# A change to a kernel

A Trainium2 kernel in raw Bass. Each change is traced through the code before it is run; then its result is given, and at the end why.

## The inputs

From the reference program:

~~~python
D_MODEL = 1024
BATCH = 1
SEQ = 1024
DEPTH = 1
DEC_BATCH = 1
DEC_SEQ = 64
PAST_LEN = 2048
CHUNK = 64
D_SSM = 512
SSM_GROUP = 16
N_GROUPS = D_SSM // SSM_GROUP
N_STATE = 64
N_HEADS = 8
N_KV_HEADS = 2
HEAD_DIM = 64
D_ATTN = N_HEADS * HEAD_DIM
KV_GROUP = N_HEADS // N_KV_HEADS
ROPE_DIM = HEAD_DIM // 4
ROPE_THETA = 500000.0
IDX_HEADS = 8
IDX_DIM = 64
TOPK_KEYS = 256
Q_BLOCK = 64
N_EXPERTS = 64
MOE_TOPK = 6
D_EXPERT = 256
D_SHARED = 256
ROUTED_SCALE = 2.5
MOE_BLOCK = 128
LN_EPS = 1e-5
ALPHA = (2 * DEPTH) ** 0.25
BETA = (8 * DEPTH) ** -0.25
IN_WIDTHS = (D_SSM, D_ATTN, N_KV_HEADS * HEAD_DIM, N_KV_HEADS * HEAD_DIM,
             IDX_HEADS * IDX_DIM, IDX_DIM, IDX_HEADS, 2 * D_MODEL)
IN_SPLITS = tuple(int(s) for s in np.cumsum(IN_WIDTHS)[:-1])
D_IN = sum(IN_WIDTHS)
kernel_name = "hybrid_s5_dsa_moe_stream_step"
~~~

The reference program's inputs, by name, type and shape:

~~~text
x_prompt: float32 [1, 1024, 1024]
x_sample: float32 [1, 64, 1024]
cache_k: float32 [1, 1, 2048, 2, 64]
cache_v: float32 [1, 1, 2048, 2, 64]
cache_idx_k: float32 [1, 1, 2048, 64]
state_ssm_re: float32 [1, 1, 32, 64]
state_ssm_im: float32 [1, 1, 32, 64]
w_in: float32 [1, 1024, 3912]
ssm_a_re: float32 [1, 32, 64]
ssm_a_im: float32 [1, 32, 64]
ssm_log_dt: float32 [1, 32]
ssm_b_re: float32 [1, 32, 64, 16]
ssm_b_im: float32 [1, 32, 64, 16]
ssm_c_re: float32 [1, 32, 16, 64]
ssm_c_im: float32 [1, 32, 16, 64]
ssm_d: float32 [1, 512]
w_glu: float32 [1, 512, 2048]
w_attn_proj: float32 [1, 512, 1024]
w_out: float32 [1, 1024, 1024]
ln1_g: float32 [1, 1024]
ln1_b: float32 [1, 1024]
w_router: float32 [1, 1024, 64]
router_bias: float32 [1, 64]
w_exp_gu: float32 [1, 64, 1024, 512]
w_exp_down: float32 [1, 64, 256, 1024]
w_sh_gu: float32 [1, 1024, 512]
w_sh_down: float32 [1, 256, 1024]
ln2_g: float32 [1, 1024]
ln2_b: float32 [1, 1024]
~~~

## The kernel

This version passes the check below. Parts that the changes do not touch are left out, as marked.

~~~python
from contextlib import ExitStack
import numpy as np
import concourse.bass as bass
from concourse import mybir
F32, F16, U8, I32, U32 = mybir.dt.float32, mybir.dt.float16, mybir.dt.uint8, mybir.dt.int32, mybir.dt.uint32
ALU, ACT, AX = mybir.AluOpType, mybir.ActivationFunctionType, mybir.AxisListType
P = 128
DM = 1024
SEQ, DEC, PAST = 1024, 64, 2048
T = SEQ + DEC
NT = 9
DK = DM // P
HD, NH, NKV = 64, 8, 2
# ... lines 14 to 36 left out
def keys(i):
    return (0, P * (i + 1)) if i < NT - 1 else (SEQ, PAST + DEC)
def split(n, m):
    return [(a, min(m, n - a)) for a in range(0, n, m)]
MASK_AT = [sum(keys(j)[1] for j in range(i)) for i in range(NT)]
MASK_W = sum(keys(j)[1] for j in range(NT))
TOK_CHUNKS = [(0, 384), (384, 384), (768, 320)]
CHOOSING = list(range(2, NT))
SELECT = 49064
class Banks:
    def __init__(self):
        self.fills, self.turn, self.at, self.counts, self.reader = [0] * 8, {}, {}, {}, [None] * 8
    def take(self, key, reader, pool, n, value, signals):
        t = (self.turn.get(pool, 0) + n - 1) // n * n % len(pool)
        self.turn[pool] = t + n
        first = pool[t]
        before = [self.reader[b] for b in range(first, first + n)]
        self.at[key] = (first, self.fills[first:first + n])
        if value is None:
            value = self.counts[reader] = self.counts.get(reader, 0) + 1
        for b in range(first, first + n):
            self.reader[b] = (reader, value)
            self.fills[b] += signals
        return first, before
def layer_program(nc, a, out):
    banks = Banks()
    with ExitStack() as ctx:
# ... lines 64 to 73 left out
        psum = ctx.enter_context(nc.psum_tensor("psum", [P, 8, 512], F32))
        arena = sb("arena", [P, 49792])
        def at(off, *shape):
            n = int(np.prod(shape))
            v = arena[:, off:off + n]
            if len(shape) == 1:
                return v
            names = "abcde"[:len(shape)]
            return v.rearrange(f"p ({' '.join(names)}) -> p {' '.join(names)}",
                               **{c: s for c, s in zip(names[1:], shape[1:])})
        xT = at(0, DK, T)
        x1T = xT
# ... lines 86 to 88 left out
        g1 = at(15424, DK, T)
# ... lines 90 to 104 left out
        iqT = at(37600, 4, T - 2 * P)
# ... lines 106 to 112 left out
        yT = at(41120, 4, T)
# ... lines 114 to 117 left out
        qT = at(41088, 4, T)
# ... lines 119 to 122 left out
        ckd = at(46976, 4, 256)
        pr = [at(34816 + 2 * SEQ * j, 2, SEQ) for j in range(3)]
        pr_s = [at(8704, 2, PAST + DEC), at(34816, 2, PAST + DEC)]
        pT = at(33600, 2, 512)
# ... lines 127 to 135 stand in the diff
        ln1 = at(44032, 2, DM)
        w_sg = at(8704, DK, 2 * DE)
        w_sd = at(32320, 2, DM)
        w_r = at(12800, DK, NE)
# ... lines 140 to 174 left out
        best = sb("best", [P, 8])
# ... lines 176 to 208 left out
        def s(name):
            if name not in S:
                S[name] = sem(name)
            return S[name]
        def bank(key, j=0):
            f, c = banks.at[key]
            return psum[:, f + j, :]
        def quad(key, n=P):
            return bank(key)[:, 0:4 * P].rearrange("p (q n) -> p q n", q=4)[:, :, 0:n]
        def await_bank(eng, key, j=0):
            f, c = banks.at[key]
            eng.wait_ge(full[f + j], c[j] + 1)
        def take_turned_probs(eng, move, n, q):
            i, _ = ATT[n]
            r, gq = rows(i), group_no[n, q]
            g0, gn = key_groups(i)[q]
# ... lines 225 to 227 left out
            await_bank(eng, ("p", n, q))
            move(pT[0:w, gq % 2, :].rearrange("p (c n) -> p c n", c=4)[:, 0:2 * gn, 0:r],
                 quad(("p", n, q), r)[0:w, 0:2 * gn, :]).then_inc(s(moved[n, q][0]), 1)
        block = ctx.enter_context(nc.Block())
        planned_in = lambda i: range(max(0, 11 * (i - 3)), max(0, min(NT * MK, 11 * (i - 2))))
        score_keys = lambda i: [(i, a0, n0) for a0, n0 in split(keys(i)[1], 512)]
        X_PARTS = ((0, 1), (1, 2), (2, 5), (5, NT - 1), (NT - 1, NT))
        x_part = lambda i: next(f"x_loaded{a0}" for a0, a1 in X_PARTS if a0 <= i < a1)
        ATT = [(i, hp_) for i in range(NT) for hp_ in range(NH // 2)]
        key_tiles = lambda i: split(keys(i)[1], P)
        key_groups = lambda i: split(len(key_tiles(i)), 2)
        group_no = {}
        for n, (i, _) in enumerate(ATT):
# ... lines 241 to 250 stand in the diff
            moved[n, q] = (name, 1 + sum(v[0] == name for v in moved.values()))
        def ahead(n):
            return n - 2 if ATT[n][0] < NT - 1 else n - 1
        def probs_at(n):
            return pr[n % 3] if ATT[n][0] < NT - 1 else pr_s[n % 2]
        score_no = {}
        for i in CHOOSING:
            for _, c0, w in score_keys(i):
# ... lines 259 to 261 left out
        def _(pe):
            def claim(key, reader, value=None, pool=tuple(range(8)), n=1, signals=1):
                first, before = banks.take(key, reader, pool, n, value, signals)
                for name, v in {b for b in before if b}:
                    pe.wait_ge(s(name), v)
                return first
            def filled(ins, key, j=0):
                ins.then_inc(full[banks.at[key][0] + j], 1)
            mm, tr = pe.matmul, pe.transpose
            pe.wait_ge(s("constants"), 9)
            for i in range(NT):
                r = rows(i)
                pe.wait_ge(s(x_part(i)), 16)
                for half in range(2):
                    b = claim(("x", i, half), "xT_ready")
# ... lines 277 to 279 left out
                    filled(last, ("x", i, half))
            pe.wait_ge(s("param_rows"), 1)
            b = claim("par", "par_ready")
            filled(tr(psum[:, b, 0:80], pst[0:80, :], ident[0:80, 0:80]), "par")
            pe.wait_ge(s("xT_ready"), 2 * NT)
            pe.wait_ge(s("w_u_loaded"), 16)
            for t in range(BL):
                if t == 4:
                    pe.wait_ge(s("c_loaded"), 16 * 32)
                    b = claim("c", "c_turned")
                    for n in range(4):
                        last = tr(psum[:, b, n * P:(n + 1) * P], cst[:, n // 2, n % 2, :], ident[:])
                    filled(last, "c")
                b = claim(("u", t), "u2_ready")
                for k in range(DK):
                    last = mm(psum[:, b, :], xT[:, k, t:SEQ:BL], w_u[:, k, :], start=k == 0, stop=k == DK - 1)
                filled(last, ("u", t))
            b = claim("u_s", "u64_ready")
            for k in range(DK):
                last = mm(psum[0:DEC, b, :], xT[:, k, SEQ:T], w_u[:, k, :], start=k == 0, stop=k == DK - 1)
            filled(last, "u_s")
            pe.wait_ge(s("u2_ready"), BL)
            for q4 in range(8):
                b = claim(("ut", q4), "uT_ready")
# ... lines 304 to 306 left out
                filled(last, ("ut", q4))
            pe.wait_ge(s("u2s_ready"), 16 * NJS)
            b = claim("uts", "uT_ready")
# ... lines 310 to 312 left out
            filled(last, "uts")
            pe.wait_ge(s("s5_operators"), 2)
            for q4 in range(8):
                b = claim(("bt", q4), "bopT_ready")
# ... lines 317 to 320 left out
                filled(last, ("bt", q4))
# ... lines 322 to 332 left out
            for q4 in range(4):
                for e in range(2):
                    claim(("k", q4, e), "k_ready")
                for q in range(4):
                    for e in range(2):
                        b, _ = banks.at["k", q4, e]
# ... lines 339 to 395 left out
            for sample in (1, 0):
                r, j0 = (NJS, NJ + 1) if sample else (NJ, 0)
                o = lambda gp, e: psum[0:r, banks.at["y", sample, gp // 4, e][0], gp % 4 * P:(gp % 4 + 1) * P]
                for gp in range(GP):
                    for e in range(2):
                        if gp % 4 == 0:
                            claim(("y", sample, gp // 4, e), "y2s_ready" if sample else "y_ready")
                        mm(o(gp, e), uT[:, 2 * gp + e, j0:j0 + r], m_op[:, 2 * gp + e, :], start=gp % 4 == 0,
                           stop=False)
                pe.wait_ge(s("state_ready"), 2 - sample)
                for gp in range(GP):
                    for part_ in range(2):
                        for e in range(2):
                            last = mm(o(gp, e), hp[e * 64:(e + 1) * 64, j0:j0 + r, part_, gp],
                                      ca[e * 64:(e + 1) * 64, part_, gp, 1:9, :].rearrange("p t c -> p (t c)"),
                                      start=False, stop=gp % 4 == 3 and part_ == 1)
                            if gp % 4 == 3 and part_ == 1:
                                filled(last, ("y", sample, gp // 4, e))
            pe.wait_ge(s("y_ready"), 8)
            b = claim("hst", "states_ready")
            for q in range(4):
                last = tr(psum[0:GP, b, q * P:(q + 1) * P], hp[:, (NJ, HC - 1)[q // 2], q % 2, :], ident[:])
            filled(last, "hst")
            for t in range(BL):
                b = claim(("yt", t), "yT_ready")
                for q in range(4):
                    last = tr(psum[:, b, q * P:(q + 1) * P], y2[:, t, q * P:(q + 1) * P], ident[:])
                filled(last, ("yt", t))
            pe.wait_ge(s("y64_ready"), 16 * NJS)
            b = claim("yts", "yT_ready")
            for q in range(4):
                last = tr(psum[:, b, q * DEC:(q + 1) * DEC], y64[0:DEC, q * P:(q + 1) * P], ident[0:DEC, 0:DEC])
            filled(last, "yts")
            for d in range(DK):
                pe.wait_ge(s(f"wgs_loaded{d % 2}"), 48 * (d // 2 + 1))
                for c, (t0, n) in enumerate(TOK_CHUNKS):
                    for key, w0, src, nk in (("gs", 0, xT, DK), ("glu", 12, yT, 4), ("val", 8, yT, 4)):
                        if key == "glu" and d == 0 and c == 0:
                            pe.wait_ge(s("yT_ready"), 9)
                        b = claim((key, d, c), "val_used" if key == "val" else "sg_ready")
                        for k in range(nk):
                            last = mm(psum[:, b, 0:n], wgs[:, d % 2, w0 + k, :], src[:, k, t0:t0 + n],
                                      start=k == 0, stop=k == nk - 1)
                        filled(last, (key, d, c))
            def z_qkv(i):
# ... lines 441 to 443 left out
                for key, c0, n in (("q", 0, 512), ("kv", 512, 256)):
                    b = claim((key, i), "zq_ready", i + 1)
                    for k in range(DK):
                        last = mm(psum[0:r, b, 0:n], xT[:, k, tok(i)], w_q[:, k, c0:c0 + n],
                                  start=k == 0, stop=k == DK - 1)
                    filled(last, (key, i))
            def turn_qkv(i):
                r = rows(i)
                pe.wait_ge(s("zq_roped"), i + 1)
                b = claim(("qT", i), "qT_ready")
                for q in range(4):
                    last = tr(psum[:, b, q * P:q * P + r], zq[0:r, i % 2, q * P:(q + 1) * P], ident[0:r, 0:r])
                filled(last, ("qT", i))
                b = claim(("kT", i), "qT_ready")
                for q in range(2):
                    last = tr(psum[:, b, q * P:q * P + r], kdup[0:r, i % 2, q * P:(q + 1) * P], ident[0:r, 0:r])
                filled(last, ("kT", i))
            def turn_cached(j):
                pe.wait_ge(s(f"ck_loaded{j % 4}"), 32 * (j // 4 + 1))
                b = claim(("ck", j), "ckT_ready")
                for q in range(2):
                    last = tr(psum[:, b, q * P:(q + 1) * P], ckd[:, j % 4, q * P:(q + 1) * P], ident[:])
                filled(last, ("ck", j))
            for i in range(NT):
                z_qkv(i)
                if i > 0:
                    turn_qkv(i - 1)
# ... lines 471 to 477 stand in the diff
                if n == 0:
                    pe.wait_ge(s("qT_ready"), 2 * NT)
                    pe.wait_ge(s("ckT_ready"), 16)
                    pe.wait_ge(s("cv_loaded"), 16)
                for c0, m in split(keys(i)[1], 512):
                    for e in range(2):
                        b = claim(("l", n, c0, e), "masked", pool=LOGITS)
                        k0 = keys(i)[0] + c0
                        filled(mm(psum[0:r, b, 0:m], qT[e * 64:(e + 1) * 64, hp_, tok(i)],
                                  kT[e * 64:(e + 1) * 64, hp_ // 2, k0:k0 + m], start=True, stop=True),
                               ("l", n, c0, e))
            def turn_probs(n, q):
                i, _ = ATT[n]
# ... lines 491 to 493 left out
                b = claim(("p", n, q), moved[n, q][0], pool=TURNED)
                g0, gn = key_groups(i)[q]
# ... lines 496 to 500 left out
                filled(last, ("p", n, q))
            def values(n, q):
                i, hp_ = ATT[n]
                r, nk = rows(i), keys(i)[1]
                if n % 2 == 0 and q == 0:
                    claim(("o", n // 2), "aT_ready", pool=OUTS)
                b = banks.at[("o", n // 2)][0]
                gq = group_no[n, q]
                g0, gn = key_groups(i)[q]
                name, value = moved[n, q]
                pe.wait_ge(s(name), value)
                for c in range(gn):
                    k0, w = key_tiles(i)[g0 + c]
                    v0 = k0 // P + (8 if i == NT - 1 else 0)
                    for e in range(2):
                        o = psum[e * 64:(e + 1) * 64, b, (n % 2) * P:(n % 2) * P + r]
                        last = mm(o, v_tm[0:w, v0, (hp_ // 2) * HD:(hp_ // 2 + 1) * HD],
                                  pT[0:w, gq % 2, (2 * c + e) * P:(2 * c + e) * P + r],
                                  start=k0 == 0, stop=k0 + w == nk)
                last.then_inc(s("pT_used"), 1)
            def sums(n):
                r, b = rows(ATT[n][0]), banks.at[("o", n // 2)][0]
                pe.wait_ge(s("rinv_ready"), n + 1)
                for e in range(2):
                    last = mm(psum[e * 64:(e + 1) * 64, b, (2 + n % 2) * P:(2 + n % 2) * P + r],
                              rinv[0:r, n % 4, e:e + 1].broadcast_to([r, HD]), ident[0:r, 0:r],
                              start=True, stop=True)
                if n % 2:
                    filled(last, ("o", n // 2))
            def attend(ns):
# ... lines 531 to 542 stand in the diff
                            sums(n - 2)
# ... lines 544 to 566 stand in the diff
                claim(("wo", i), "res_ready", n=2, pool=SIX)
                for j in range(2):
                    for k in range(DK):
                        last = mm(psum[0:r, banks.at[("wo", i)][0] + j, :], g1[:, k, tok(i)],
                                  w_o[:, k, j * 512:(j + 1) * 512], start=k == 0, stop=k == DK - 1)
                    filled(last, ("wo", i), j)
            def turn_x1(i):
                r = rows(i)
                pe.wait_ge(s("x1_ready"), i + 1)
                for half in range(2):
                    b = claim(("x1", i, half), "x1T_ready", pool=SIX)
                    for q in range(4):
                        last = tr(psum[:, b, q * P:q * P + r], x1[0:r, i, 4 * half + q::DK], ident[0:r, 0:r])
                    filled(last, ("x1", i, half))
            def project_x1(i, key, w, n, reader):
                r = rows(i)
                b = claim((key, i), reader, pool=SIX)
                for k in range(DK):
                    last = mm(psum[0:r, b, 0:n], x1T[:, k, tok(i)], w[:, k, :], start=k == 0, stop=k == DK - 1)
                filled(last, (key, i))
            def rank(i):
                r = rows(i)
                pe.wait_ge(s("sel_ready"), i + 1)
                b = claim(("rk", i), "rk_ready", pool=SIX)
                if i > 0:
                    pe.wait_ge(s("cum_ready"), i)
                    mm(psum[0:r, b, 0:NE], ones[:, 0:r], cum[:], start=True, stop=False)
                filled(mm(psum[0:r, b, 0:NE], tri[0:r, 0:r], sel[0:r, i % 2, :], start=i == 0, stop=True), ("rk", i))
            def turn_hidden(i):
                r = rows(i)
                pe.wait_ge(s("hsh_ready"), i + 1)
                b = claim(("ht", i), "hshT_ready", pool=SIX)
                for k in range(2):
                    last = tr(psum[:, b, k * P:k * P + r], hsh[0:r, i % 2, k::2], ident[0:r, 0:r])
                filled(last, ("ht", i))
            def shared_down(i):
                r = rows(i)
                pe.wait_ge(s("hshT_ready"), i + 1)
                claim(("sd", i), "base_ready", n=2, pool=SIX)
                for j in range(2):
                    for k in range(2):
                        last = mm(psum[0:r, banks.at[("sd", i)][0] + j, :], hshT[:, i % 2, k * P:k * P + r],
                                  w_sd[:, k, j * 512:(j + 1) * 512], start=k == 0, stop=k == 1)
                    filled(last, ("sd", i), j)
            pe.wait_ge(s("mixed_ready"), DK * 3)
            pe.wait_ge(s("w_o_loaded"), 16)
            def shared_up(i):
                b = claim(("sg", i), "hsh_ready", pool=(6 + i,) if i < 2 else SIX)
                for k in range(DK):
                    last = mm(psum[0:rows(i), b, 0:2 * DE], x1T[:, k, tok(i)], w_sg[:, k, :],
                              start=k == 0, stop=k == DK - 1)
                filled(last, ("sg", i))
# ... lines 619 to 698 left out
        def _(sp):
            def ld(dst, src, name, small=False):
                sp.dma_start(dst, src, allow_slow_non_contiguous=small).then_inc(s(name), 16)
# ... lines 702 to 721 left out
            for q, name in enumerate(("ssm_b_re", "ssm_b_im")):
                ld(braw[:, q, :, :], a[name][0].rearrange("(q e) n c -> (e n) q c", e=2), "b_loaded")
            for q, name in enumerate(("ssm_c_re", "ssm_c_im")):
# ... lines 725 to 754 left out
            for q, key in enumerate(("hre_p", "him_p")):
                ld(out[key][0, 0].rearrange("(q e) n -> q (e n)", e=2), hst[0:16, q, :], "h_stored")
            for q, key in enumerate(("hre_s", "him_s")):
                ld(out[key][0, 0].rearrange("(q e) n -> q (e n)", e=2), hst[0:16, 2 + q, :], "h_stored")
            def load_wgs(d):
                if d >= 2:
                    await_bank(sp, ("val", d - 2, 2))
# ... lines 762 to 774 left out
            sp.wait_ge(s("acc_cleared"), 16 * 4)
            def load_cached(j):
                if j >= 4:
                    await_bank(sp, ("ck", j - 4))
# ... lines 779 to 783 left out
            for i in range(NT):
# ... lines 785 to 788 left out
                sp.wait_ge(s("zq_roped"), i + 1)
                kd, vd = (out["k_p"][0, 0, tok(i)], out["v_p"][0, 0, tok(i)]) if i < NT - 1 else \
                    (out["k_s"][0, 0], out["v_s"][0, 0])
                ld(kd.rearrange("t h d -> t (h d)"), zq[0:r, i % 2, 512:640], f"k_stored{i % 2}")
# ... lines 793 to 817 stand in the diff
                    sp.wait_ge(s("normed"), i - 1)
                src = a["x_prompt"][0, tok(i), :] if i < NT - 1 else a["x_sample"][0]
                ld(xre[0:rows(i), i % 2, :], src, f"xre_loaded{i % 2}")
            sp.wait_ge(s("mixed_ready"), 3 * DK)
            load_xre(0)
            load_xre(1)
            for q, name in enumerate(("ln1_g", "ln1_b")):
# ... lines 825 to 864 left out
            for q, name in enumerate(("ln2_g", "ln2_b")):
# ... lines 866 to 876 left out
            sp.wait_ge(s("k_stored0"), 16 * 5)
            sp.wait_ge(s("k_stored1"), 16 * 4)
            sp.wait_ge(s("ik_stored0"), 16 * 5)
            sp.wait_ge(s("ik_stored1"), 16 * 4)
            sp.wait_ge(s("h_stored"), 64)
        @block.gpsimd
        def _(pool):
            steps = [0]
            def step(ins):
                steps[0] += 1
                ins.then_inc(pool_step, 1)
                pool.wait_ge(pool_step, steps[0])
# ... lines 889 to 902 left out
            pool.iota(dump[:], [[0, 1]], base=T + 1, channel_multiplier=1,
# ... lines 904 to 919 left out
            def rotate(z, r, i, h0, nh):
# ... lines 921 to 925 left out
                for q, (x, w) in enumerate(((lo, cos), (hi, sin), (lo, sin), (hi, cos))):
                    steps[0] += 1
                    tt(tmp[q], x, w, ALU.mult).then_inc(pool_step, 1)
                pool.wait_ge(pool_step, steps[0])
                steps[0] += 1
# ... lines 931 to 941 left out
            for d in range(DK):
                for c, (t0, n) in enumerate(TOK_CHUNKS):
                    pool.wait_ge(s("val_used"), m + 1)
                    tt(g1[:, d, t0:t0 + n], sg[:, 2 * (m % 2), 0:n], sg[:, 2 * (m % 2) + 1, 0:n],
                       ALU.mult).then_inc(s("sg_used"), 1)
                    m += 1
            for i in range(NT):
                r = rows(i)
                pool.wait_ge(s("zq_ready"), i + 1)
                if i >= 2:
                    await_bank(pool, ("kT", i - 2))
                rotate(zq[0:r, i % 2, 0:640], r, i, 0, 10)
                dup = kdup[0:r, i % 2, :].rearrange("p (h e d) -> p h e d", h=2, e=2)
                k2 = zq[0:r, i % 2, 512:640].rearrange("p (h d) -> p h d", h=2)
                step(pool.tensor_copy(dup[:, :, 0, :], k2))
                pool.tensor_copy(dup[:, :, 1, :], k2).then_inc(s("zq_roped"), 1)
# ... lines 958 to 964 stand in the diff
                r = rows(i)
                x = x1[0:r, i, :]
                pool.wait_ge(s("normed"), i + 1)
                step(tt(x, x, ln1[0:r, 0, :], ALU.mult))
                tt(x, x, ln1[0:r, 1, :], ALU.add).then_inc(s("x1_ready"), 1)
            pool.wait_ge(s("acc_cleared"), 16 * 4)
# ... lines 971 to 1030 left out
        def _(act):
            def f(dst, src, fn=ACT.Copy, **kw):
                return act.activation(dst, src, fn, **kw)
            def take(key, dst, src, name, fn=ACT.Copy, **kw):
                await_bank(act, key)
                f(dst, src, fn, **kw).then_inc(s(name), 1)
# ... lines 1037 to 1067 left out
            def take_zi(i):
# ... lines 1069 to 1071 left out
                if i >= 2:
                    await_bank(act, ("iqT", i - 2) if i - 2 in CHOOSING else ("ikT", i - 2))
                    act.wait_ge(s(f"ik_stored{i % 2}"), 16 * (i // 2))
                await_bank(act, ("iq", i))
                f(z[:, 0:512], bank(("iq", i))[0:r, :])
                await_bank(act, ("ik", i))
                f(z[:, 512:576], bank(("ik", i))[0:r, 0:64])
                f(iws[0:r, i, :], bank(("ik", i))[0:r, 64:72], scale=8 ** -0.5).then_inc(s("zi_ready"), 1)
# ... lines 1080 to 1094 left out
            for i in range(NT):
# ... lines 1096 to 1100 left out
                if i == 7:
                    for q4 in range(4):
                        take(("cik", q4), ikT[:, SEQ + q4 * 512:SEQ + (q4 + 1) * 512], bank(("cik", q4)), "cik_ready")
# ... lines 1104 to 1106 left out
            for sample in (1, 0):
                r, y = (NJS, y2s) if sample else (NJ, y2)
                for key in [("y", sample, q4, e) for q4 in range(4) for e in range(2)]:
                    take(key, y[0:r].rearrange("p t (q g e c) -> p q e g t c", q=4, g=4, e=2)[:, key[2], key[3]],
                         bank(key)[0:r].rearrange("p (g t c) -> p g t c", g=4, t=BL),
# ... lines 1112 to 1115 left out
            take("hst", hst[0:16].rearrange("p a n -> p (a n)"), bank("hst")[0:16, :], "states_ready")
            for t in range(BL):
                take(("yt", t), yT[:, :, t:SEQ:BL], quad(("yt", t)), "yT_ready")
            take("yts", yT[:, :, SEQ:T], bank("yts")[:, 0:4 * DEC].rearrange("p (q n) -> p q n", q=4), "yT_ready")
            m = 0
            for d in range(DK):
                for c, (t0, n) in enumerate(TOK_CHUNKS):
                    if m >= 2:
                        act.wait_ge(s("sg_used"), m - 1)
                    for q, key in enumerate(("gs", "glu")):
                        take((key, d, c), sg[:, 2 * (m % 2) + q, 0:n], bank((key, d, c))[:, 0:n], "sg_ready",
                             ACT.Sigmoid)
                    m += 1
                if d == 0:
                    act.wait_ge(s("zeros_ready"), 1)
                    for j in range(2):
                        half = slice(j * 512, j * 512 + 512)
                        act.dma_start(acc_d[T:ACC, half], zeros).then_inc(s("acc_cleared"), 16)
                        act.dma_start(x1_d[T:ACC, half], zeros).then_inc(s("acc_cleared"), 16)
            def take_qkv(i):
                r, z = rows(i), zq[0:rows(i), i % 2, :]
                if i >= 2:
                    await_bank(act, ("qT", i - 2))
                    act.wait_ge(s(f"k_stored{i % 2}"), 16 * (i // 2))
                if i == 0:
                    act.wait_ge(s("h_stored"), 64)
                await_bank(act, ("q", i))
                f(z[:, 0:512], bank(("q", i))[0:r, :])
                await_bank(act, ("kv", i))
                f(z[:, 512:640], bank(("kv", i))[0:r, 0:128])
                f(v_tm[0:r, i if i < NT - 1 else 24, :], bank(("kv", i))[0:r, 128:256]).then_inc(s("zq_ready"), 1)
            def take_qk_turned(i):
# ... lines 1148 to 1151 left out
                take(("qT", i), qT[:, :, tok(i)], quad(("qT", i), r), "qT_ready")
                take(("kT", i), kT[:, :, k0:k0 + r], quad(("kT", i), r)[:, 0:2, :], "qT_ready")
            for i in range(NT):
                take_qkv(i)
                if i > 0:
                    take_qk_turned(i - 1)
                    for j in (2 * i - 2, 2 * i - 1):
                        take(("ck", j), kT[:, :, SEQ + j * P:SEQ + (j + 1) * P], quad(("ck", j))[:, 0:2, :],
                             "ckT_ready")
            take_qk_turned(NT - 1)
            def soften(n, e):
                i, _ = ATT[n]
                r, nk = rows(i), keys(i)[1]
                act.wait_ge(s("nbias_ready"), n + 1)
                p = probs_at(n)[0:r, e, 0:nk]
# ... lines 1167 to 1189 stand in the diff
                r = rows(i)
                act.wait_ge(s("var_ready"), i + 1)
                f(lst[0:r, i % 2, 1:2], lst[0:r, i % 2, 0:1], ACT.Sqrt).then_inc(s("std_ready"), 1)
                act.wait_ge(s("rstd_ready"), i + 1)
                f(x1[0:r, i, :], xre[0:r, i % 2, :], ACT.Identity, bias=lst[0:r, i % 2, 3:4],
                  scale=lst[0:r, i % 2, 2:3]).then_inc(s("normed"), 1)
            def after_norm(i):
# ... lines 1197 to 1199 left out
                take(("r", i), rsc[0:r, i % 2, :], bank(("r", i))[0:r, 0:NE], "rsc_ready", ACT.Sigmoid)
            for i in range(NT + 2):
                if 0 <= i - 1 < NT:
                    for half in range(2):
                        key = ("x1", i - 1, half)
                        take(key, x1T[:, 4 * half:4 * half + 4, tok(i - 1)], quad(key, rows(i - 1)), "x1T_ready")
# ... lines 1206 to 1209 left out
            for i in range(NT + 1):
                if i < NT:
                    await_bank(act, ("sg", i))
                    if i >= 2:
                        await_bank(act, ("ht", i - 2))
                    f(hsh[0:rows(i), i % 2, :], bank(("sg", i))[0:rows(i), 0:DE], ACT.Silu
                      ).then_inc(s("silu_ready"), 1)
                if i > 0:
                    r = rows(i - 1)
                    take(("ht", i - 1), hshT[:, (i - 1) % 2, :].rearrange("p (k n) -> p k n", k=2)[:, :, 0:r],
# ... lines 1220 to 1267 left out
        def _(dve):
            steps = [0]
            def step(ins):
                steps[0] += 1
                ins.then_inc(dve_step, 1)
                dve.wait_ge(dve_step, steps[0])
# ... lines 1274 to 1358 left out
            await_bank(dve, ("b", GP - 1))
# ... lines 1360 to 1391 left out
            def selection():
# ... lines 1393 to 1396 left out
                def count(op):
                    for g, i in enumerate(CHOOSING):
                        r, n = rows(i), keys(i)[1]
                        ins = ts(hits[g % 2][0:r, 0:n], score(i), thr[0:r, g:g + 1], None, op, ALU.add,
                                 accum_out=cnt[0:r, g:g + 1])
                        steps[0] += 1
                        ins.then_inc(dve_step, 1)
                        dve.wait_ge(dve_step, steps[0] - 1 if g < len(CHOOSING) - 1 else steps[0])
# ... lines 1405 to 1433 left out
                for g, i in enumerate(CHOOSING):
                    r, n = rows(i), keys(i)[1]
# ... lines 1436 to 1443 left out
                    mask_step[i] = steps[0]
                    yield 5 * n / 960 + 0.4
            pieces, owed = [selection()], [0.0]
            def choose(us):
                owed[0] += us
                while owed[0] > 0 and pieces:
                    cost = next(pieces[0], None)
                    if cost is None:
# ... lines 1452 to 1455 left out
            for i in CHOOSING:
                if i == NT - 1:
                    await_bank(dve, ("cik", 3))
# ... lines 1459 to 1462 left out
            for d in range(DK):
                for c, (t0, n) in enumerate(TOK_CHUNKS):
                    dve.wait_ge(s("sg_ready"), 2 * m + 2)
                    await_bank(dve, ("val", d, c))
                    v_ = sg[:, 2 * (m % 2), 0:n]
                    tt(v_, bank(("val", d, c))[:, 0:n], v_, ALU.mult).then_inc(s("val_used"), 1)
# ... lines 1469 to 1474 stand in the diff
                r, p = rows(i), probs_at(n)
                dve.wait_ge(dve_step, mask_step[i])
                chunks = split(keys(i)[1], 512)
                for q, (c0, w) in enumerate(chunks):
                    for e in range(2):
                        key = ("l", n, c0, e)
                        await_bank(dve, key)
                        dve.tensor_tensor_reduce(out=p[0:r, e, c0:c0 + w], in0=bank(key)[0:r, 0:w],
                                                 in1=mk[0:r, MASK_AT[i] + c0:MASK_AT[i] + c0 + w], scale=1.0,
                                                 scalar=TAKEN, op0=ALU.add, op1=ALU.max,
                                                 accum_out=mx[0:r, n % 2, e, q:q + 1]).then_inc(s("masked"), 1)
                        maskings[0] += 1
                dve.wait_ge(s("masked"), maskings[0])
                top = mx[0:r, n % 2, :, 0]
                if len(chunks) > 1:
                    top = mx1[0:r, :]
                    step(dve.reduce_max(top, mx[0:r, n % 2, :, 0:len(chunks)], AX.X))
# ... lines 1492 to 1502 stand in the diff
                tt(o, v[:, 0:2, :], o, ALU.mult).then_inc(s("aT_ready"), 1)
            def attend(ns):
                mask(ns[0])
                mask(ns[1])
                for n in ns:
                    r = rows(ATT[n][0])
                    dve.wait_ge(s("probs"), 2 * n + 2)
# ... lines 1510 to 1520 stand in the diff
                        mask(n + 1)
                    dve.wait_ge(s("probs"), 2 * n + 2)
# ... lines 1523 to 1528 stand in the diff
                for d, c in steps:
# ... lines 1530 to 1540 stand in the diff
                if n > 1:
                    dve.wait_ge(s("normed"), n - 1)
                for q_ in range(2):
                    last = dve.bn_stats(stats[0:r, n % 2, q_, :], x[:, q_ * 512:(q_ + 1) * 512])
                step(last)
# ... lines 1546 to 1552 left out
            def residual(i):
                r = rows(i)
                dve.wait_ge(s(f"xre_loaded{i % 2}"), 16 * (i // 2 + 1))
                f0 = banks.at[("wo", i)][0]
                for j in range(2):
                    await_bank(dve, ("wo", i), j)
# ... lines 1559 to 1588 left out
            def gate_shared(i):
                r = rows(i)
                dve.wait_ge(s("silu_ready"), i + 1)
                await_bank(dve, ("sg", i))
                h = hsh[0:r, i % 2, :]
                tt(h, h, bank(("sg", i))[0:r, DE:2 * DE], ALU.mult).then_inc(s("hsh_ready"), 1)
            def count(i):
                r = rows(i)
                await_bank(dve, ("rk", i))
                dve.tensor_copy(rk[0:r, i, :], bank(("rk", i))[0:r, 0:NE]).then_inc(s("rk_ready"), 1)
# ... lines 1599 to 1602 left out
            def add_shared(i):
                r = rows(i)
                f0 = banks.at[("sd", i)][0]
                for j in range(2):
                    await_bank(dve, ("sd", i), j)
# ... lines 1608 to 1617 left out
            await_bank(dve, "cnt")
            cn, nb_, bend, base_ = (cnt[:, q_, :] for q_ in range(4))
            dve.tensor_copy(cn, bank("cnt")[:, 0:NE]).then_inc(s("blocks_planned"), 1)
# ... lines 1621 to 1649 left out
            for i in range(NT + 1):
                if i < NT:
                    gate_shared(i)
                if i == NT - 1:
                    await_bank(dve, "tab")
# ... lines 1655 to 1756 left out
~~~

## The check

Each version is built for the chip and then run in the instruction-level simulator with its race detector on. The run must end, and the outputs must be finite and agree with the reference within bounds. A version can fail by a data race, a semaphore race, a deadlock, NaN or inf, wrong values, a read of memory that it has not written, or a refusal by the build. The simulator fills memory that was never written with NaN and refuses most reads of bytes that still belong to an earlier tile.

## Change 1, to the kernel above

~~~diff
--- before.py
+++ after.py
@@ -127,9 +127,9 @@
         zeros = at(47040, 512)
         flags = arena[:, 48000:48000 + 1056].bitcast(F16)
         hits = [arena[:, 48000 + 528 * u:48000 + 528 * (u + 1)].bitcast(U8) for u in range(2)]
-        aT = at(45440, 4, T)
-        wap = at(8704, 2, 12, P)
-        sga = at(8704 + 3072, 4, 384)
+        aT = qT
+        wap = at(45440, 2, 12, P)
+        sga = at(48512, 3, 384)
         w_o = at(R, DK, DM)
         xre = at(47104, 2, DM)
         x1 = at(34816, NT, DM)
@@ -241,10 +241,21 @@
             for q in range(len(key_groups(i))):
                 group_no[n, q] = len(group_no)
         PROMPT, SAMPLE = range(4 * (NT - 1)), range(4 * (NT - 1), 4 * NT)
-        EARLY, LATE = [(d, c) for d in range(DK) for c in range(2)], [(d, 2) for d in range(DK)]
-        STEPS = EARLY + LATE
+        STEPS = [(d, c) for c in range(3) for d in range(DK)]
+        LATE = STEPS[2 * DK:]
         step_no = {dc: m for m, dc in enumerate(STEPS)}
-        WAPS = [("early", d) for d in range(DK)] + [("late", d) for d in range(DK)]
+        among = [(key, d, c, k) for d, c in STEPS[:2 * DK] for key, nk in (("ga", DK), ("ao", 4)) for k in range(nk)]
+        gates_in = {}
+        for n, (i, _) in enumerate(ATT):
+            share = 3 if i < NT - 1 else 2
+            for q in range(len(key_groups(i))):
+                if (n, q) == (SAMPLE[0], 0):
+                    gates_in[n, q], among = among[:12], among[12:]
+                elif i >= 3 and q >= 1:
+                    gates_in[n, q], among = among[:share], among[share:]
+        assert not among
+        ends_in = lambda n, q, key: [(d, c) for key_, d, c, k in gates_in.get((n, q), ())
+                                     if key_ == key and k == (DK if key == "ga" else 4) - 1]
         moved = {}
         for n, q in group_no:
             name = "pT_by_vector" if n in SAMPLE and q >= 2 else "pT_by_scalar"
@@ -471,7 +482,7 @@
                     turn_cached(2 * i - 2)
                     turn_cached(2 * i - 1)
             turn_qkv(NT - 1)
-            LOGITS, TURNED, OUTS = (0, 1, 2, 3), (4, 5), (6, 7)
+            LOGITS, GATES, TURNED, OUTS = (0, 1, 2), (3,), (4, 5), (6, 7)
             def logits(n):
                 i, hp_ = ATT[n]
                 r = rows(i)
@@ -531,12 +542,18 @@
                 first = [n for n in ns if ahead(n) < ns[0]]
                 for n in first:
                     logits(n)
+                if ns is SAMPLE:
+                    for piece in gates_in[ns[0], 0]:
+                        gate_matmul(*piece)
                 groups = [(n, q) for n, q in group_no if n in ns]
                 for m, (n, q) in enumerate(groups):
                     for n2 in (n + 1, n + 2):
                         if q == 0 and n2 in ns and n2 not in first and ahead(n2) == n:
                             logits(n2)
                     turn_probs(n, q)
+                    if q > 0:
+                        for piece in gates_in.get((n, q), ()):
+                            gate_matmul(*piece)
                     if m > 0:
                         values(*groups[m - 1])
                         if q == 0 and n - 2 >= ns[0]:
@@ -544,23 +561,26 @@
                 values(*groups[-1])
                 for n in ns[-2:]:
                     sums(n)
-            def gate_attention(steps):
-                for d, c in steps:
-                    t0, n = TOK_CHUNKS[c]
-                    w = WAPS.index(("late" if c == 2 else "early", d))
-                    pe.wait_ge(s(f"wap_loaded{w % 2}"), 32 * (w // 2 + 1))
-                    for key, w0, src, nk in (("ga", 0, xT, DK), ("ao", 8, aT, 4)):
-                        if (key, d, c) in (("ao", *EARLY[0]), ("ao", *LATE[0])):
-                            pe.wait_ge(s("aT_ready"), len(ATT if c == 2 else PROMPT) // 2)
-                        b = claim((key, d, c), "sga_ready" if key == "ga" else "ao_used")
-                        for k in range(nk):
-                            last = mm(psum[:, b, 0:n], wap[:, w % 2, w0 + k, :], src[:, k, t0:t0 + n],
-                                      start=k == 0, stop=k == nk - 1)
-                        filled(last, (key, d, c))
+            def gate_matmul(key, d, c, k, pool=GATES):
+                t0, n = TOK_CHUNKS[c]
+                m = step_no[d, c]
+                w0, src, nk = (0, xT, DK) if key == "ga" else (8, aT, 4)
+                if k == 0:
+                    if key == "ga":
+                        pe.wait_ge(s(f"wap_loaded{m % 2}"), 32 * (m // 2 + 1))
+                    elif d == 0:
+                        pe.wait_ge(s("aT_ready"), 6 * (c + 1))
+                    claim((key, d, c), "sga_ready" if key == "ga" else "ao_used", pool=pool)
+                last = mm(psum[:, banks.at[key, d, c][0], 0:n], wap[:, m % 2, w0 + k, :], src[:, k, t0:t0 + n],
+                          start=k == 0, stop=k == nk - 1)
+                if k == nk - 1:
+                    filled(last, (key, d, c))
             attend(PROMPT)
-            gate_attention(EARLY)
             attend(SAMPLE)
-            gate_attention(LATE)
+            for d, c in LATE:
+                for key, nk in (("ga", DK), ("ao", 4)):
+                    for k in range(nk):
+                        gate_matmul(key, d, c, k, pool=tuple(range(8)))
             SIX = (0, 1, 2, 3, 4, 5)
             def project(i):
                 r = rows(i)
@@ -793,25 +813,25 @@
                 ld(vd.rearrange("t h d -> t (h d)"), v_tm[0:r, i if i < NT - 1 else 24, :], "v_stored")
             w_ap = a["w_attn_proj"][0]
             def load_wap(w):
-                part_, d = WAPS[w]
+                d = STEPS[w][0]
                 if w >= 2:
-                    before, d0 = WAPS[w - 2]
-                    await_bank(sp, ("ao", d0, 2 if before == "late" else 1))
+                    await_bank(sp, ("ao", *STEPS[w - 2]))
                 ld(wap[:, w % 2, 0:8, :], by_chunk(w_in[:, 2888 + d * P:2888 + (d + 1) * P]), f"wap_loaded{w % 2}")
                 ld(wap[:, w % 2, 8:12, :], w_ap[:, d * P:(d + 1) * P].rearrange("(k p) f -> p k f", p=P),
                    f"wap_loaded{w % 2}")
-            sp.wait_ge(s("masked"), 2 * sum(len(split(keys(ATT[n][0])[1], 512)) for n in PROMPT))
-            for w in range(DK):
+            sp.wait_ge(s("qT_ready"), 2 * NT)
+            sp.wait_ge(s("ckT_ready"), 16)
+            sp.wait_ge(s("k_stored0"), 16 * 5)
+            sp.wait_ge(s("k_stored1"), 16 * 4)
+            load_wap(0)
+            sp.wait_ge(s("chosen"), 1)
+            for w in range(1, 2 * DK + 2):
                 load_wap(w)
-            name, value = moved[len(ATT) - 2, len(key_groups(NT - 1)) - 1]
-            sp.wait_ge(s(name), value)
-            load_wap(DK)
-            load_wap(DK + 1)
             sp.wait_ge(s("aT_ready"), len(ATT) // 2)
             ld(w_o, a["w_out"][0].rearrange("(k p) f -> p k f", p=P), "w_o_loaded")
             sp.wait_ge(s("v_stored"), 16 * NT)
             ld(w_sd, a["w_sh_down"][0].rearrange("(p k) f -> p k f", k=2), "w_s_loaded")
-            for w in range(DK + 2, 2 * DK):
+            for w in range(2 * DK + 2, 3 * DK):
                 load_wap(w)
             def load_xre(i):
                 if i >= 2:
@@ -958,7 +978,7 @@
             for m, (d, c) in enumerate(STEPS):
                 t0, n = TOK_CHUNKS[c]
                 pool.wait_ge(s("ao_used"), m + 1)
-                tt(g1[:, d, t0:t0 + n], g1[:, d, t0:t0 + n], sga[:, m % 4, 0:n],
+                tt(g1[:, d, t0:t0 + n], g1[:, d, t0:t0 + n], sga[:, m % 3, 0:n],
                    ALU.add).then_inc(s("mixed_ready"), 1)
             pool.wait_ge(s("ln1_loaded"), 32)
             for i in range(NT):
@@ -1167,23 +1187,28 @@
                 f(p, p, ACT.Exp, bias=nbias[0:r, n % 2, e:e + 1], scale=HD ** -0.5,
                   accum_out=rsum[0:r, n % 2, e:e + 1]).then_inc(s("probs"), 1)
             def attend(ns):
+                if ns is SAMPLE:
+                    gate_attention(ends_in(ns[0], 0, "ga"))
                 for e in range(2):
                     soften(ns[0], e)
                 for n, q in group_no:
                     if n in ns:
                         if ns is PROMPT or q < 2:
                             take_turned_probs(act, f, n, q)
+                        if q > 0:
+                            gate_attention(ends_in(n, q, "ga"))
                         for e in range(2):
                             if n + 1 in ns and q == (min(e, len(key_groups(ATT[n][0])) - 1) if ns is PROMPT else 1):
                                 soften(n + 1, e)
             def gate_attention(steps):
                 for d, c in steps:
                     m, n = step_no[d, c], TOK_CHUNKS[c][1]
-                    if m >= 4:
-                        act.wait_ge(s("mixed_ready"), m - 3)
-                    take(("ga", d, c), sga[:, m % 4, 0:n], bank(("ga", d, c))[:, 0:n], "sga_ready", ACT.Sigmoid)
+                    if m == 0:
+                        act.wait_ge(s("chosen"), 1)
+                    if m >= 3:
+                        act.wait_ge(s("mixed_ready"), m - 2)
+                    take(("ga", d, c), sga[:, m % 3, 0:n], bank(("ga", d, c))[:, 0:n], "sga_ready", ACT.Sigmoid)
             attend(PROMPT)
-            gate_attention(EARLY)
             attend(SAMPLE)
             gate_attention(LATE)
             def norm(i):
@@ -1469,6 +1494,7 @@
                     choose(CHOOSE_GLU if m < 3 * DK - 2 else 0)
                     m += 1
             choose(1e9)
+            dve.memset(best[0:1, 0:1], 0.0).then_inc(s("chosen"), 1)
             maskings = [0]
             def mask(n):
                 i, _ = ATT[n]
@@ -1492,11 +1518,6 @@
                 ts(nbias[0:r, n % 2, :], top, -HD ** -0.5, None, ALU.mult).then_inc(s("nbias_ready"), 1)
             def take_values(m):
                 i, hp_ = ATT[2 * m]
-                if m == 0:
-                    dve.wait_ge(s("acc_cleared"), 16 * 4)
-                    dve.wait_ge(s("h_stored"), 64)
-                    dve.wait_ge(s("k_stored0"), 16 * 5)
-                    dve.wait_ge(s("k_stored1"), 16 * 4)
                 await_bank(dve, ("o", m))
                 v, o = quad(("o", m), rows(i)), aT[:, hp_:hp_ + 2, tok(i)]
                 step(dve.tensor_copy(o, v[:, 2:4, :]))
@@ -1510,11 +1531,17 @@
                     dve.reciprocal(rinv[0:r, n % 4, :], rsum[0:r, n % 2, :]).then_inc(s("rinv_ready"), 1)
                     if n % 2 and n - 3 >= ns[0]:
                         take_values((n - 3) // 2)
+                    if n > 0:
+                        for q in range(1, len(key_groups(ATT[n - 1][0]))):
+                            gate_attention(ends_in(n - 1, q, "ao"))
                     if n + 2 in ns:
                         mask(n + 2)
+                for q in range(1, len(key_groups(ATT[ns[-1]][0]))):
+                    gate_attention(ends_in(ns[-1], q, "ao"))
                 take_values(ns[-1] // 2)
             def attend_sample():
                 mask(SAMPLE[0])
+                gate_attention(ends_in(SAMPLE[0], 0, "ao"))
                 for n in SAMPLE:
                     r = rows(NT - 1)
                     if n + 1 in SAMPLE:
@@ -1523,6 +1550,8 @@
                     dve.reciprocal(rinv[0:r, n % 4, :], rsum[0:r, n % 2, :]).then_inc(s("rinv_ready"), 1)
                     for q in range(2, len(key_groups(NT - 1))):
                         take_turned_probs(dve, dve.tensor_copy, n, q)
+                        gate_attention(ends_in(n, q - 1, "ao"))
+                    gate_attention(ends_in(n, len(key_groups(NT - 1)) - 1, "ao"))
                 for m in (-2, -1):
                     take_values(len(ATT) // 2 + m)
             def gate_attention(steps):
@@ -1530,11 +1559,9 @@
                     m, n = step_no[d, c], TOK_CHUNKS[c][1]
                     dve.wait_ge(s("sga_ready"), m + 1)
                     await_bank(dve, ("ao", d, c))
-                    v_ = sga[:, m % 4, 0:n]
+                    v_ = sga[:, m % 3, 0:n]
                     tt(v_, bank(("ao", d, c))[:, 0:n], v_, ALU.mult).then_inc(s("ao_used"), 1)
             attend(PROMPT)
-            gate_attention(EARLY)
-            dve.wait_ge(s("mixed_ready"), len(EARLY))
             attend_sample()
             gate_attention(LATE)
             def variance(x, r, n):
~~~

### Trace

1. The diff, hunk by hunk.
- Arena: `aT = qT` (floats 41088..45440); `wap` moves to 45440..48512; `sga` shrinks to 3 slots at 48512..49664.
- Schedule: `STEPS` becomes c-major; `among`, `gates_in` and `ends_in` spread 192 gate matmuls over the attention groups.
- PE banks: `LOGITS` goes from four banks to `(0, 1, 2)`, `GATES = (3,)`; `TURNED` and `OUTS` stay.
- PE `attend`: gate pieces follow `turn_probs`; `gate_attention` becomes `gate_matmul`, with late steps after the sample.
- SP: `load_wap` follows `STEPS`, with waits on `qT_ready`, `ckT_ready`, `k_stored*` and `chosen`.
- Pool, ACT, DVE: `sga` index mod 3; ACT and DVE do gate steps inside `attend`; DVE adds a memset of `best` signalling `chosen`, and loses four waits in `take_values`.

2. Does `aT = qT` overwrite queries still to be read? `take_values(m)` writes heads `hp_:hp_+2` of `tok(i)` after `await_bank(dve, ("o", m))`. That fill comes from `sums(2m+1)` on PE, later than the logits of n = 2m and 2m+1, the only readers of those columns. The Trainium skill states that MATMULs start and complete in program order, so this closes. Later overlays, `x1` (34816..44032) and `ln1` (44032..46080), follow `mixed_ready`, hence all gate matmuls.

3. Do `wap` and `sga` land on live bytes? Slot 0 is 45440..46976; it meets the end of `yT` (45472), whose PE reads precede the qkv matmuls. SP waits `qT_ready` 18 and both `k_stored` totals. Slot 1, 46976..48512, meets `ckd` (46976..48000), `zeros` and `hits`; SP has waited `ckT_ready`, `acc_cleared` and `chosen`. `h_stored` is waited by ACT before its first qkv copy, and `qT_ready` follows that. `sga` meets `hits` and the bytes from `SELECT`; ACT waits `chosen` at m == 0. Other tenants of these ranges are in lines left out. No conflict is shown.

4. Do the piece counts fit? Prompt slots with i >= 3 and q >= 1 per head pair: 1, 2, 2, 3, 3 for i = 3..7, so 11. Four head pairs give 44 slots of 3, or 132 pieces, 11 whole steps. The sample's first slot takes 12. Its 32 later slots of 2 hold the remaining 48. `assert not among` holds.

5. Does PE ask for `aT` too early? Step 0 uses slots (12,1), (13,1), (14,1), (15,1). Its first `ao` piece is piece 8, in (14,1), and waits `aT_ready` 6, that is m = 5 (n = 10, 11). DVE does `take_values(5)` at n = 13, and PE issues `sums(11)` at (13,0). That is earlier on both sides, so it closes. For c = 1 the value is 12, tiles 0..5; for c = 2 it is 18.

6. Does the single `GATES` bank turn? Step 0 ends in (15,1); step 1's first `ga`, in (16,1), needs `ao_used` 1, which DVE gives in iteration 16 after `probs` 34. ACT softens n = 16 at (15,0) and (15,1), before PE's need. Taken alone, this bank's cycle closes. A step ending mid-n, such as (25,1) with the next starting at (25,2), also closes: `soften(26, 1)` is at ACT's (25,1).

7. What does the smaller `LOGITS` do? `logits(n)` makes one claim per 512-key chunk and per e: `split(keys(i)[1], 512)`. For i <= 3 there are at most 512 keys, one chunk, two claims. For i = 4 there are 640 keys, two chunks, four claims. Formerly four claims fitted four banks. With three banks, the fourth claim of one n takes the bank of its first claim and waits `masked` at the value recorded for that same n's first claim. PE therefore cannot finish `logits(n)` until DVE has begun `mask(n)`.

8. First such n is 16. `ahead(16)` is 14, so PE issues it at (14,0). DVE reaches `mask(16)` in iteration 14. There n is even, so `take_values` is skipped, and the ends of n = 13 hold no `ao` end. `probs` 30 needs `soften(14)`, done by ACT at (13,0) and (13,1). DVE enters `mask(16)`, frees the first bank, and PE gets its fourth bank. No hang here.

9. Next n is 17. PE at (15,0) runs, in this order:
`if q == 0 and n2 in ns and n2 not in first and ahead(n2) == n:` / `logits(n2)`, then `turn_probs(n, q)`, then `values(*groups[m - 1])`, then `sums(n - 2)`, which is `sums(13)`.
Inside `logits(17)` the fourth claim waits for the first reduction of `mask(17)`.

10. Where is DVE then? Iteration 15 waits `probs` 32, reachable since `soften(15)` runs at ACT's (14,0) and (14,1). It does the reciprocal, then `if n % 2 and n - 3 >= ns[0]: take_values((n - 3) // 2)`, which is `take_values(6)`. That begins with `await_bank(dve, ("o", 6))`. Only after it does `if n + 2 in ns: mask(n + 2)` reach `mask(17)`.

11. Who fills `("o", 6)`? In `sums(n)`, `if n % 2: filled(last, ("o", n // 2))`, so it is `sums(13)`. `sums(12)`, issued at (14,0), gives no fill. `sums(13)` stands after `logits(17)` in PE's program. So PE waits for `mask(17)`, DVE waits for `sums(13)`, and each lies behind the other's wait.

12. Can another instruction break the ring? The wait is on `masked`, incremented only by DVE's mask reductions as printed, and DVE's queue is in order. ACT does not signal it. Could the wait be met by an earlier count? The recorded value is the running claim number of `logits(17)`'s first claim, and `mask` emits one increment per claim in the same order; all earlier n give less. The ring is independent of timing.

13. The remaining places, briefly. The sample's logits need ten claims, but `mask(n + 1)` there precedes the `probs` wait in the iteration, so three banks suffice in that part. The three `sga` slots carry matching `mixed_ready` waits, `m - 2`. The memset of `best` is a legal SBUF write on VectorE, signalled by itself after the selection.

14. Ranking. Left-out tenants of 45440..49664 offer only a possible race, and nothing printed supports one. The ring in steps 9 to 11 is certain on every schedule and is met at n = 15, when the first gate step has not finished. The forecast is that PE stops in `logits(17)` on `masked`, DVE stops in `take_values(6)`, and the run hangs.

Verdict before the run: it deadlocks (chance of passing: 4 in 100).

### Result

The version deadlocked.

~~~text
DeadlockException: Deadlock detected!
simulate(): machine quiescent with 26 timeline(s) still parked — deadlock:
  core 0 I-2384: parked on SemWait { wait: SyncWait { sync_type: semaphore, id: 159, ant_name: Some("masked"), wait_mode: sem_ge_imm, wait_value: Some(37), wait_reg: None }, receive_overhead_ns: 29 }
  core 0 I-5041: parked on SemWait { wait: SyncWait { sync_type: semaphore, id: 103, ant_name: Some("bank_full3"), wait_mode: sem_ge_imm, wait_value: Some(49), wait_reg: None }, receive_overhead_ns: 0 }
  core 0 I-6464: parked on SemWait { wait: SyncWait { sync_type: semaphore, id: 168, ant_name: Some("ao_used"), wait_mode: sem_ge_imm, wait_value: Some(1), wait_reg: None }, receive_overhead_ns: 35 }
[cut]
~~~

## Trying a fix

Steps 9 to 11 found this ring. In the message, I-2384 parks on `masked` 37: tiles 0 to 3 give 32, n = 16 gives 33 to 36, so 37 is the first reduction of `mask(17)`, behind `take_values(6)` on DVE. `ao_used` 1 is Pool's wait for the first gate step.

~~~diff
--- before.py
+++ after.py
@@ -1530,6 +1530,4 @@
                     dve.wait_ge(s("probs"), 2 * n + 2)
                     dve.reciprocal(rinv[0:r, n % 4, :], rsum[0:r, n % 2, :]).then_inc(s("rinv_ready"), 1)
-                    if n % 2 and n - 3 >= ns[0]:
-                        take_values((n - 3) // 2)
                     if n > 0:
                         for q in range(1, len(key_groups(ATT[n - 1][0]))):
@@ -1537,4 +1535,6 @@
                     if n + 2 in ns:
                         mask(n + 2)
+                    if n % 2 and n - 3 >= ns[0]:
+                        take_values((n - 3) // 2)
                 for q in range(1, len(key_groups(ATT[ns[-1]][0]))):
                     gate_attention(ends_in(ns[-1], q, "ao"))
~~~

DVE now drains `logits(n + 2)` before waiting for `sums(n - 2)`, PE's own order. Gate ends stay ahead of `mask`, since a next gate step inside n - 1 needs `ao_used` before PE reaches those logits. The later `take_values` still precedes the `OUTS` claim that needs it, at n + 1, and every `aT_ready` wait of the prompt. The main risk is a hidden race over left-out tenants of the moved `wap` and `sga`, or in the sample part, which has not run yet. Chance of passing: 77 in 100.

The patched version passed the check.

The run confirms that the ring is gone and that the sample part, which had not run before, passes too; the patched version was not run on a chip. The patch cures the fault: it adds no wait and keeps three logit banks and the interleaved gate steps. It gives up only the early place of `take_values` in odd iterations, now behind `mask(n + 2)`. The sample part needs no such move, as its `take_values` calls stand after the loop.

## Why change 1 failed

The rule comes from the code: in-order queues whose semaphore waits form a cycle cannot go on, whatever the timing. Before the change the four claims of n = 16 filled the four banks, so the fourth claim of `logits(17)` waited only on `mask(16)`, which DVE issues in iteration 14, ahead of `take_values(6)`. A chip would hang too; the Trainium skill's page on debugging hangs names unsatisfiable semaphore waits as a cause (not run).

The trace in hindsight. The forecast of the trace was right, and steps 7 to 11 decided it. Step 3 leaned on left-out lines for other tenants of 45440..49664; the patched version, which keeps those offsets, passes the simulator's check. That pass also supports step 6's single gate bank and step 13's view of the sample part; on a chip neither was run. No second fault showed once the ring was gone.

To carry over. When a change takes a bank from a rotating pool, count the claims one call makes against the new pool size. If a call can wait on its own earlier claim, check that the engine freeing that bank does not first wait for something the claiming engine issues after the call.
